# A change to a kernel

A Trainium2 kernel in Tile. Each change is traced through the code before it is run; then its result is given, and at the end why.

## The inputs

From the reference program:

~~~python
D_MODEL = 1024
BATCH = 1
SEQ = 1024
DEPTH = 2
HEAD_DIM = 64
N_HEADS = D_MODEL // HEAD_DIM
N_KV_HEADS = 4
GROUP = N_HEADS // N_KV_HEADS
HQ = N_HEADS * HEAD_DIM
HKV = N_KV_HEADS * HEAD_DIM
N_A_LAYERS = DEPTH // 2
N_B_LAYERS = DEPTH - N_A_LAYERS
SWA_WINDOW = 128
Q_BLOCK = 128
N_BRANCH = 3
CMP_LEN = 32
CMP_STRIDE = 16
CMP_HIDDEN = 256
SEL_BLOCK = 64
SEL_TOP = 8
SEL_FORCE_LOCAL = 2
SEL_CHUNK = 32
NSA_WINDOW = 512
NUM_BUCKETS = 32
MAX_DISTANCE = 128
EPS = 1e-6
NEG = -1e30
FORCE_BONUS = 1e6
A_IN = 2 * HQ + 2 * HKV
B_IN = HQ + N_BRANCH * N_HEADS + N_BRANCH * HQ
kernel_name = "yoco_swa_sink_nsa_hybrid"
_drawn_inputs = setup_inputs
def setup_inputs(seed: int = 0) -> dict:
    key = jax.random.key(seed)
    ks = jax.random.split(key, 24)
    f32 = jnp.float32
    nrm = lambda k, shape, s: jax.random.normal(k, shape, f32) * s
    return {
        "x": nrm(ks[0], (BATCH, SEQ, D_MODEL), 1.0),
        "rel_table": nrm(ks[1], (NUM_BUCKETS, N_HEADS), 0.5),
        "a_norm": 1.0 + nrm(ks[2], (N_A_LAYERS, D_MODEL), 0.02),
        "a_w_in": nrm(ks[3], (N_A_LAYERS, D_MODEL, A_IN), D_MODEL ** -0.5),
        "a_q_gain": 1.0 + nrm(ks[4], (N_A_LAYERS, HEAD_DIM), 0.02),
        "a_k_gain": 1.0 + nrm(ks[5], (N_A_LAYERS, HEAD_DIM), 0.02),
        "a_sink": nrm(ks[6], (N_A_LAYERS, N_HEADS), 1.0),
        "a_w_out": nrm(ks[7], (N_A_LAYERS, HQ, D_MODEL), HQ ** -0.5),
        "kv_norm": 1.0 + nrm(ks[8], (D_MODEL,), 0.02),
        "kv_w": nrm(ks[9], (D_MODEL, 2 * N_BRANCH * HKV), D_MODEL ** -0.5),
        "kv_k_gain": 1.0 + nrm(ks[10], (N_BRANCH, HEAD_DIM), 0.02),
        "cmp_k_pos": nrm(ks[11], (CMP_LEN, HEAD_DIM), 0.1),
        "cmp_k_w1": nrm(ks[12], (CMP_LEN * HEAD_DIM, CMP_HIDDEN), (CMP_LEN * HEAD_DIM) ** -0.5),
        "cmp_k_w2": nrm(ks[13], (CMP_HIDDEN, HEAD_DIM), CMP_HIDDEN ** -0.5),
        "cmp_v_pos": nrm(ks[14], (CMP_LEN, HEAD_DIM), 0.1),
        "cmp_v_w1": nrm(ks[15], (CMP_LEN * HEAD_DIM, CMP_HIDDEN), (CMP_LEN * HEAD_DIM) ** -0.5),
        "cmp_v_w2": nrm(ks[16], (CMP_HIDDEN, HEAD_DIM), CMP_HIDDEN ** -0.5),
        "b_norm": 1.0 + nrm(ks[17], (N_B_LAYERS, D_MODEL), 0.02),
        "b_w_in": nrm(ks[18], (N_B_LAYERS, D_MODEL, B_IN), D_MODEL ** -0.5),
        "b_q_gain": 1.0 + nrm(ks[19], (N_B_LAYERS, HEAD_DIM), 0.02),
        "b_w_out": nrm(ks[20], (N_B_LAYERS, HQ, D_MODEL), HQ ** -0.5),
    }
def setup_inputs(seed=0):
    import zlib
    import numpy as np
    out = dict(_drawn_inputs(seed))
    spreads = {}
    factors = {'a_norm': 8.0,
     'a_q_gain': 8.0,
     'a_k_gain': 8.0,
     'a_sink': 7.599,
     'kv_norm': 8.0,
     'kv_k_gain': 8.0,
     'cmp_k_pos': 8.0,
     'cmp_v_pos': 13.44,
     'b_norm': 8.0,
     'b_q_gain': 8.0}
    for name, (base, spread) in spreads.items():
        noise = np.random.default_rng([zlib.crc32(name.encode()), seed]).standard_normal(out[name].shape)
        drawn = base * np.exp(spread * noise) if base else spread * noise
        out[name] = __import__('jax').numpy.asarray(drawn.astype(out[name].dtype))
    for name, factor in factors.items():
        out[name] = (out[name] * factor).astype(out[name].dtype)
    return out
~~~

## The kernel

This version passes the check below. Parts that the changes do not touch are left out, as marked.

~~~python
import math
from contextlib import ExitStack
import numpy as np
import concourse.bass as bass
import concourse.tile as tile
from concourse import mybir
from concourse._compat import with_exitstack
F32 = mybir.dt.float32
F32R = mybir.dt.float32r
I32 = mybir.dt.int32
AF = mybir.ActivationFunctionType
ALU = mybir.AluOpType
# ... lines 13 to 15 left out
P = 128
S = 1024
D = 1024
NT = S // P
KC = D // P
NH = 16
NKV = 4
GRP = NH // NKV
HD = 64
# ... lines 25 to 27 left out
VW = 512
VOFF = 144
HW = 273
QW = 1072
CW = 268
ENC = 2048
def _bcast(ap, n, axis):
    shape = list(ap.shape)
    return ap.unsqueeze(axis).to_broadcast(shape[:axis] + [n] + shape[axis:])
def weave(lists):
    order = sorted(((k + 0.5) / len(x), z, k) for z, x in enumerate(lists) for k in range(len(x)))
    for _, z, k in order:
        lists[z][k]()
def pipeline(units):
    depth = len(units[0])
    for t in range(len(units) + depth - 1):
        weave([units[t - s][s] for s in range(depth - 1, -1, -1) if 0 <= t - s < len(units)])
class Trunk:
# ... lines 46 to 49 left out
        self.turn = 0
        self.small = ctx.enter_context(tc.tile_pool(name="small", bufs=1))
        self.st = ctx.enter_context(tc.tile_pool(name="st", bufs=3))
        self.ps = ctx.enter_context(tc.tile_pool(name="ps", bufs=4, space=PSUM))
        self.dram = ctx.enter_context(tc.tile_pool(name="dram", bufs=1, space=DRAM))
    def mm(self, name):
        return self.ps.tile([P, 512], F32, tag="mm", name=name)
    def tp(self, name):
        return self.ps.tile([P, 512], F32, tag="tp", name=name, bufs=2)
    def ob(self, name):
        return self.ps.tile([P, 512], F32, tag="ob", name=name, bufs=2)
    def copy(self, out, in_):
        self.flip ^= 1
        if self.flip:
            self.nc.scalar.copy(out, in_)
        else:
            self.nc.vector.tensor_copy(out, in_)
# ... lines 67 to 69 left out
        v.tensor_scalar(x, ss, scale, EPS, op0=ALU.mult, op1=ALU.add)
# ... lines 71 to 75 left out
        for _ in range(3):
# ... lines 77 to 80 left out
    def split(self, hi, lo, src, scale=None, lo_engine=None):
        nc = self.nc
        if scale is None:
            nc.scalar.copy(hi, src)
            (lo_engine or nc.vector).tensor_tensor(lo, src, hi.bitcast(F32), op=ALU.subtract)
        else:
            nc.scalar.activation(hi, src, AF.Copy, scale=scale)
            nc.vector.scalar_tensor_tensor(
                lo, src, scale, hi.bitcast(F32), op0=ALU.mult, op1=ALU.subtract
            )
    def load_w(self, w, c0, n, name, kt=8, r0=0):
        out = []
        for q in range(kt // 4):
            stg = self.wp.tile([P, 4, CW], F32, tag="stage", name=f"sg_{name}_{q}", bufs=2)
            self.nc.sync.dma_start(
                stg[:, :, :n],
# ... lines 97 to 103 stand in the diff
        h, o = divmod(i, 4)
        mm = self.nc.tensor.matmul
        for k in range(KC):
            xh, xl = (xt[h][:, z, k, o * P : (o + 1) * P] for z in (0, 1))
            wh, wl = (w[k // 4][:, z, k % 4, :n] for z in (0, 1))
            mm(ps[:, :n], xh, wh, start=(k == 0), stop=False)
            mm(ps[:, :n], xh, wl, start=False, stop=False)
            mm(ps[:, :n], xl, wh, start=False, stop=(k == KC - 1))
    def proj_feat(self, ps, xt, h, w, c):
        mm = self.nc.tensor.matmul
        for k in range(KC):
            xh, xl = (xt[h][:, z, k, :] for z in (0, 1))
            wh, wl = (w[k // 4][:, z, k % 4, c : c + P] for z in (0, 1))
            mm(ps, wh, xh, start=(k == 0), stop=False)
            mm(ps, wl, xh, start=False, stop=False)
# ... lines 119 to 146 stand in the diff
        self.valid0 = c[:, 2 * P + 64 : 2 * P + 65]
# ... lines 148 to 186 stand in the diff
        src = bass.AP(
            tensor=self.vecd.tensor, offset=self.vecd.offset, ap=[[1, P], [VW, NH], [1, HW]]
        )
        self.nc.sync.dma_start(h, src)
        return h
    def headnorm(self, pool, raw, nh, name):
        sq = pool.tile([P, nh * HD], F32, tag="sq", name=f"sq_{name}", bufs=1)
        self.nc.gpsimd.tensor_tensor(sq[:, : nh * HD], raw, raw, op=ALU.mult)
        ss = self.st.tile([P, NH], F32, tag="hs", name=f"hs_{name}")
        self.nc.vector.tensor_reduce(
            ss[:, :nh], sq[:, : nh * HD].rearrange("p (h d) -> p h d", d=HD), axis=AX.X, op=ALU.add
        )
        return self.rsqrt(ss[:, :nh], nh, 1.0 / HD, name)
    def dup(self, pool, raw, rs, nh, name, db=2):
        kd = pool.tile([P, 4, 2, HD], F32, tag="dup", name=f"dup_{name}", bufs=db)
        src = _bcast(raw.rearrange("p (h d) -> p h d", d=HD), 2, 2)
# ... lines 203 to 218 stand in the diff
            dst[HD:], src[HD:], gain[HD:], dst[HD:].bitcast(F32), op0=ALU.mult, op1=ALU.subtract
        )
    def query_tile(self, pool, raw, rs, h, gain, name):
        nc = self.nc
        kd = self.dup(pool, raw[:, h * 256 : (h + 1) * 256], rs[:, 4 * h : 4 * h + 4], 4, name, 1)
# ... lines 224 to 232 left out
    def pv_steps(self, pool, get, v, h, blocks, name):
# ... lines 234 to 236 left out
        def transpose(j):
            _, p = get()
            t = self.tp(f"pt_{name}_{j}")
            for z, g in enumerate((0, 2, 1, 3)):
                nc.tensor.transpose(t[:, z * P : (z + 1) * P], p[:, g, j * P : (j + 1) * P], self.ident)
            pt = pool.tile([P, 512], F32, tag="pt", name=f"pts_{name}_{j}", bufs=4)
            self.evac(pt, t)
            pts[j] = pt
        def product(j):
            o, _ = get()
            pt = pts.pop(j)
            for z in (0, 1):
                nc.tensor.matmul(
                    o[z * HD : (z + 1) * HD, :256],
                    v[:, blocks[j], h * HD : (h + 1) * HD],
                    pt[:, z * 256 : (z + 1) * 256],
                    start=(j == 0),
                    stop=(j == n - 1),
                )
        def step(j):
            def run():
                if j < n:
                    transpose(j)
                if j:
                    product(j - 1)
# ... lines 262 to 268 stand in the diff
            self.nc.vector.tensor_copy(out, in_)
    def z_chunk(self, pool, xt, w, c, ud, name):
        nc = self.nc
        for h in range(2):
            ps = self.mm(f"z_{name}_{h}")
            self.proj_feat(ps, xt, h, w, c)
            t = pool.tile([P, 512], F32, tag="zt", name=f"zt_{name}_{h}", bufs=2)
            nc.scalar.activation(t, ps, AF.Tanh, scale=0.5)
            u = pool.tile([P, 512], F32, tag="zu", name=f"zu_{name}_{h}", bufs=2)
            nc.vector.scalar_tensor_tensor(u, t, 1.0, ps, op0=ALU.add, op1=ALU.mult)
# ... lines 279 to 301 stand in the diff
        )
    def layer_a(self, qg):
        nc, tc, a = self.nc, self.tc, self.a
        self.uza = self.dram.tile([NT, NKV, P, 2, P], F32, name="uza")
        kv = tc.tile_pool(name="akv", bufs=1)
        kvp = kv.__enter__()
        kst = kvp.tile([P, NKV, S], F32R, name="akst")
        v = kvp.tile([P, NT, NKV * HD], F32, name="av")
        rs = []
# ... lines 311 to 339 stand in the diff
                for i in range(NT):
                    ps = self.mm(f"aq_{c}_{i}")
                    self.proj_tok(ps, xt, i, w, 256)
                    self.copy(q[i][:, c * 256 : (c + 1) * 256], ps[:, :256])
            for i in range(NT):
# ... lines 345 to 352 left out
        gt = []
        with tc.tile_pool(name="a2", bufs=2, side="right") as p2:
            dd = p2.tile([P, NH, 2 * P], F32, name="dda", bufs=1)
            with tc.tile_pool(name="hk", bufs=1, side="right") as ph:
# ... lines 357 to 369 left out
    def attn_a(self, pool, i, h, q, rs, kst, v, dd, gt, qg):
# ... lines 371 to 373 left out
        b0 = max(0, i - 1)
# ... lines 375 to 380 left out
            def run():
                if j == 0:
                    c["p"] = pool.tile([P, GRP, 256], F32, tag="p", name=f"p_{nm}", bufs=3)
                    c["mx"] = self.st.tile([P, GRP], F32, tag="mx", name=f"mx_{nm}")
                p, mx = c["p"], c["mx"]
                s = self.mm(f"s_{nm}_{j}")
                for z in range(2):
                    g = 2 * j + z
                    out = s[:, z * 256 : z * 256 + n]
                    self.qk(out, c["q"], g, kst[:, h, b0 * P : b0 * P + n])
                    nc.vector.tensor_tensor_reduce(
                        p[:, g, :n], out, dd[:, 4 * h + g, 256 - n :], 1.0, NEG, ALU.add, ALU.max, mx[:, g : g + 1]
                    )
# ... lines 394 to 400 left out
            es = self.st.tile([P, GRP], F32, tag="es", name=f"es_{nm}")
# ... lines 402 to 407 left out
        def scale():
            p, es, sums = c["p"], c["es"], c["sums"]
            nc.vector.tensor_tensor(sums, sums, es, op=ALU.add)
            r = self.st.tile([P, GRP], F32, tag="r", name=f"r_{nm}")
            nc.vector.reciprocal(r, sums)
            nc.vector.tensor_scalar(r, r, 0.5, None, op0=ALU.mult)
            for g in range(GRP):
                self.weigh(p[:, g, :n], r[:, g : g + 1], n, g < 2)
        def get():
            if "o" not in c:
                c["o"] = self.ob(f"o_{nm}")
            return c["o"], c["p"]
        def close():
            if gt[i] is None:
                gt[i] = qg.tile([P, KC, P], F32, tag="qg", name=f"ag_{i}")
# ... lines 423 to 425 left out
        pv = self.pv_steps(pool, get, v, h, list(range(b0, i + 1)), nm)
        return [[prep], [scores(0), scores(1), soft, scale], pv + [close]]
    def weigh(self, p, r, n, pool):
        if pool:
            self.nc.gpsimd.tensor_tensor(p, p, r.to_broadcast([P, n]), op=ALU.mult)
        else:
            self.nc.vector.tensor_scalar(p, p, r, None, op0=ALU.mult)
    def mid(self, gt, xt, pm):
# ... lines 434 to 461 stand in the diff
        nc.sync.dma_start(pt, pos.rearrange("(m t) d -> m (t d)", t=2))
        t = self.tp(f"pos_{name}")
        nc.tensor.transpose(t[:, :16], pt, self.ident[:16, :16])
        self.split(e[:, 0, ENC : ENC + 16], e[:, 1, ENC : ENC + 16], t[:, :16])
        nc.vector.memset(e[:, :, ENC + 16 :].bitcast(F32), 0.0)
        ph = [self.mm(f"hid_{name}_{c}") for c in range(2)]
        mm = nc.tensor.matmul
        for q in range(4):
            w = self.load_w(w1, 0, 256, f"{name}w{q}", kt=4, r0=q * 512)[0]
            for c in range(2):
                for kk in range(4):
                    k = 4 * q + kk
                    eh, el = (e[:, z, k : k + 8 * 257 + 1 : 8] for z in (0, 1))
                    wh, wl = (w[:, z, kk, c * P : (c + 1) * P] for z in (0, 1))
# ... lines 476 to 479 left out
        for c in range(2):
# ... lines 481 to 484 left out
            th = pool.tile([P, 256], F32, tag="th", name=f"th_{name}_{c}", bufs=2)
            nc.scalar.activation(th, hb, AF.Tanh, scale=0.5)
            u = pool.tile([P, 256], F32, tag="cu", name=f"cu_{name}_{c}", bufs=2)
            nc.vector.scalar_tensor_tensor(u, th, 1.0, hb, op0=ALU.add, op1=ALU.mult)
            us.append(u)
# ... lines 490 to 500 stand in the diff
        for z in range(2):
            r = slice(z * HD, (z + 1) * HD)
            sv = t[r].rearrange("p (h c z) -> p z h c", h=NKV, z=2)[:, z]
            dst = [
                e[r, y, :ENC].rearrange("p (h c) -> p h c", h=NKV)[:, :, i * 64 : (i + 1) * 64] for y in (0, 1)
            ]
            self.split(dst[0], dst[1], sv)
    def shared_kv(self, xt, kp, p1):
        nc, tc, a = self.nc, self.tc, self.a
        kw = a["kv_w"]
        self.kc = kp.tile([P, NKV, HD], F32R, name="kc")
        self.vbd = kp.tile([P, NKV, P], F32, name="vbd")
        self.ks = kp.tile([P, NKV, S], F32R, name="ks")
# ... lines 514 to 528 stand in the diff
                for c in range(2):
                    nc.tensor.matmul(
# ... lines 531 to 537 stand in the diff
            t = self.tp("ckt")
            for m in range(2):
                nc.tensor.transpose(t[:, m * P : (m + 1) * P], kd[:, m].rearrange("p a d -> p (a d)"), self.ident)
            self.key_stack(self.kc, t[:, :256].rearrange("p (h c) -> p h c", h=NKV), self.kg[0])
            us, w2 = self.compress(p1, a["cmp_v_w1"], a["cmp_v_w2"], a["cmp_v_pos"], es[1], "cv")
# ... lines 543 to 550 left out
                        )
            nc.vector.memset(self.vbd, 0.0)
            for z in range(2):
                r = slice(z * HD, (z + 1) * HD)
# ... lines 555 to 574 stand in the diff
        rs, gates = [], []
        for c in range(4):
            w = self.load_w(w_in, c * CW, CW, f"bq{c}")
            for i in range(NT):
# ... lines 579 to 584 stand in the diff
            nc.vector.tensor_copy(k, r)
            rs.append(k)
            gl = self.small.tile([P, 3, NH], F32, tag="gl", name=f"gl_{i}", bufs=NT)
            gf = gl.rearrange("p b h -> p (b h)")
            nc.scalar.activation(gf, q[i][:, D:], AF.Tanh, scale=0.5)
            nc.vector.tensor_scalar(gf, gf, 0.25, 0.25, op0=ALU.mult, op1=ALU.add)
            gates.append(gl)
        self.uzb = self.dram.tile([NT, NKV, P, 6, P], F32, name="uzb")
        for b in range(3):
            for c in range(4):
                w = self.load_w(w_in, QW + b * D + c * 256, 256, f"bz{b}{c}")
                for z in range(2):
                    self.z_chunk(p1, xt, w, z * P, self.uzb[:, c, :, 2 * b + z, :], f"b{b}{c}{z}")
        return q, rs, gates
    def branch(self, pool, nm, h, q, kst, v, b0, i, gate, near, far, tag, width, done):
        nc = self.nc
        nb = i - b0 + 1
        banks = [nb] if nb <= 4 else [nb // 2, nb - nb // 2]
        n = nb * P
        c = {"reg": 0}
        def scores(g):
            def run():
# ... lines 607 to 638 left out
        def soft():
            negm = self.st.tile([P, GRP], F32, tag="negm", name=f"negm_{nm}")
            nc.vector.tensor_reduce(negm, c["mx"][:, :, : c["reg"]], axis=AX.X, op=ALU.max, negate=True)
            c["sums"] = self.st.tile([P, GRP], F32, tag="sums", name=f"sums_{nm}")
            for g in range(GRP):
                self.softmax_rows(c["p"], n, negm, g, c["sums"])
        def scale():
            r = self.st.tile([P, GRP], F32, tag="r", name=f"r_{nm}")
# ... lines 647 to 653 stand in the diff
            return c["o"], c["p"]
        pv = self.pv_steps(pool, get, v, h, list(range(b0, i + 1)), nm)
        return [scores(g) for g in range(GRP)] + [soft], [scale], pv + [lambda: done(c["o"])]
    def attn_b(self, pool, i, h, q, rs, gates, gt, qg):
        nc = self.nc
        nm = f"b{i}_{h}"
        hs = slice(4 * h, 4 * h + 4)
# ... lines 661 to 666 left out
        def cmp_scores():
# ... lines 668 to 670 left out
            c["pc"] = pc = pool.tile([P, GRP, HD], F32, tag="pc", name=f"pc_{nm}", bufs=2)
# ... lines 672 to 678 left out
        def cmp_soft():
            pc = c["pc"]
            sums = self.st.tile([P, GRP], F32, tag="sums", name=f"sumc_{nm}")
            nc.vector.tensor_reduce(sums, pc, axis=AX.X, op=ALU.add)
            r = self.st.tile([P, GRP], F32, tag="r", name=f"rc_{nm}")
# ... lines 684 to 690 stand in the diff
            nc.vector.scalar_tensor_tensor(pf, pc, TINY, pc, op0=ALU.is_ge, op1=ALU.mult)
            ic = self.st.tile([P, 1 + HD], F32, tag="ic", name=f"ic_{nm}")
            nc.vector.memset(ic[:, :1], 0.0)
            nc.vector.tensor_reduce(ic[:, 1:], pf.rearrange("p g c -> p c g"), axis=AX.X, op=ALU.add)
            sc = self.st.tile([P, 16], F32, tag="sc", name=f"sc_{nm}")
# ... lines 696 to 706 left out
            m4 = sel[:, j0 : j0 + 4].unsqueeze(1).unsqueeze(3).to_broadcast([P, GRP, 4, HD])
            for g in range(GRP):
                nc.gpsimd.tensor_tensor(
                    ns[:, g].rearrange("p (b k) -> p b k", k=HD), near[:, g].rearrange("p (b k) -> p b k", k=HD),
# ... lines 711 to 717 stand in the diff
            for j in range(2):
                nc.tensor.transpose(
                    t[:, j * P : (j + 1) * P], c["pc"][:, 2 * j : 2 * j + 2, :].rearrange("p g c -> p (g c)"), self.ident
                )
            c["pt"] = pt = pool.tile([P, 512], F32, tag="pt", name=f"ptsc_{nm}", bufs=4)
            self.evac(pt[:, :256], t[:, :256])
        def cmp_v():
            oc = self.ob(f"oc_{nm}")
            nc.tensor.matmul(oc[:, :256], self.vbd[:, h, :], c["pt"][:, :256], start=True, stop=True)
            if gt[i] is None:
                gt[i] = qg.tile([P, KC, P], F32, tag="qg", name=f"bg_{i}")
            c["acc"] = gt[i][:, 2 * h : 2 * h + 2, :]
            nc.vector.tensor_tensor(c["acc"], pair(oc), c["uz"][:, 0:2, :], op=ALU.mult)
        def gated(b):
            def run(o):
                t1 = pool.tile([P, 2, P], F32, tag="t1", name=f"t{b}_{nm}", bufs=2)
                nc.vector.tensor_tensor(t1, pair(o), c["uz"][:, 2 * b : 2 * b + 2, :], op=ALU.mult)
                nc.gpsimd.tensor_tensor(c["acc"], c["acc"], t1, op=ALU.add)
            return run
        b0 = max(0, i - 4)
# ... lines 738 to 741 left out
        ws, wn, wv = self.branch(
# ... lines 743 to 745 left out
        ss, sn, sv = self.branch(
            pool, f"s{nm}", h, lambda: c["q"], self.ks, self.vs, 0, i, gates[:, 1, hs],
            lambda: near if c["sel"] is None else c["ns"], far_sel, "psl", 1024, gated(1),
        )
        first = [prep, cmp_scores, cmp_soft] + ([select] if i >= 4 else []) + [cmp_gate]
# ... lines 751 to 757 stand in the diff
        qpool = tc.tile_pool(name="qga", bufs=9)
        qg = qpool.__enter__()
        gt = self.layer_a(qg)
        xpool = tc.tile_pool(name="xt", bufs=1, side="right")
        xp = xpool.__enter__()
        xt = self.new_xt(xp, "kv")
        with tc.tile_pool(name="mid", bufs=2, side="right") as pm:
            self.mid(gt, xt, pm)
# ... lines 766 to 784 stand in the diff
        with tc.tile_pool(name="b2", bufs=2, side="right") as p2:
            self.dd = p2.tile([P, NH, 2 * P], F32, name="ddb", bufs=1)
            self.cb = p2.tile([P, NH, 120], F32, name="cb", bufs=1)
            self.winm = p2.tile([P, 2 * P], F32, name="winm", bufs=1)
            self.vs = p2.tile([P, NT, NKV * HD], F32, name="vs", bufs=1)
# ... lines 790 to 799 left out
            units = []
            for i in range(NT):
                gt.append(None)
                for h in range(NKV):
                    units.append(self.attn_b(p2, i, h, q[i], rs[i], gates[i], gt, qg))
            pipeline(units)
# ... lines 806 to 819 stand in the diff
def kernel_body(ctx: ExitStack, tc: tile.TileContext, **a):
    Trunk(ctx, tc, a).build()
def _constants():
    c = np.zeros((P, 2 * P + 65), np.float32)
# ... lines 824 to 863 left out
~~~

## The check

Each version is built for the chip and then run in the instruction-level simulator with its race detector on. The run must end, and the outputs must be finite and agree with the reference within bounds. A version can fail by a data race, a semaphore race, a deadlock, NaN or inf, wrong values, a read of memory that it has not written, or a refusal by the build. The simulator fills memory that was never written with NaN and refuses most reads of bytes that still belong to an earlier tile. Tile gives a tile its slot at its first write; tiles of one tag take their slots in the order in which the code first writes them, while other ready work may be reordered; a deadlock over slots is found when the kernel is built.

## Change 1, to the kernel above

~~~diff
--- before.py
+++ after.py
@@ -97,7 +97,7 @@
                 w[r0 + q * 512 : r0 + (q + 1) * 512, c0 : c0 + n].rearrange("(k p) n -> p k n", p=P),
             )
             sl = self.wp.tile([P, 2, 4, CW], F32R, tag="w", name=f"w_{name}_{q}", bufs=self.wbufs)
-            self.split(sl[:, 0, :, :n], sl[:, 1, :, :n], stg[:, :, :n], lo_engine=self.nc.gpsimd)
+            self.split(sl[:, 0, :, :n], sl[:, 1, :, :n], stg[:, :, :n])
             out.append(sl)
         return out
     def proj_tok(self, ps, xt, i, w, n):
@@ -119,28 +119,32 @@
             mm(ps, wh, xl, start=False, stop=(k == KC - 1))
     def norm_t(self, pool, x, rstd, g, xt, i, name):
         nc = self.nc
-        xn = pool.tile([P, D], F32, tag="xn", name=f"xn_{name}_{i}", bufs=2)
-        nc.vector.scalar_tensor_tensor(xn, x, rstd, g, op0=ALU.mult, op1=ALU.mult)
         h, o = divmod(i, 4)
-        for k in range(0, KC, 4):
-            t = self.tp(f"xt_{name}_{i}_{k}")
-            for j in range(4):
-                nc.tensor.transpose(t[:, j * P : (j + 1) * P], xn[:, (k + j) * P : (k + j + 1) * P], self.ident)
-            src = t.rearrange("p (j c) -> p j c", j=4)
-            self.split(
-                xt[h][:, 0, k : k + 4, o * P : (o + 1) * P],
-                xt[h][:, 1, k : k + 4, o * P : (o + 1) * P],
-                src,
-            )
+        def scale():
+            nc.vector.scalar_tensor_tensor(x, x, rstd, g, op0=ALU.mult, op1=ALU.mult)
+        def turn(k):
+            def run():
+                t = self.tp(f"xt_{name}_{i}_{k}")
+                for j in range(4):
+                    nc.tensor.transpose(t[:, j * P : (j + 1) * P], x[:, (k + j) * P : (k + j + 1) * P], self.ident)
+                src = t.rearrange("p (j c) -> p j c", j=4)
+                self.split(
+                    xt[h][:, 0, k : k + 4, o * P : (o + 1) * P],
+                    xt[h][:, 1, k : k + 4, o * P : (o + 1) * P],
+                    src,
+                )
+            return run
+        return [scale, turn(0), turn(4)]
     def new_xt(self, pool, name):
         return [pool.tile([P, 2, KC, 512], F32R, tag="xt", name=f"xt_{name}_{h}", bufs=2) for h in range(2)]
     def sumsq(self, pool, x, ss, name):
-        junk = pool.tile([P, D], F32, tag="xn", name=f"jk_{name}", bufs=2)
-        self.nc.scalar.activation(junk, x, AF.Square, accum_out=ss)
+        junk = pool.tile([P, D], F32, tag="jk", name=f"jk_{name}", bufs=1)
+        self.nc.scalar.activation(junk[:, : x.shape[-1]], x, AF.Square, accum_out=ss)
     def constants(self):
         nc, a, sm = self.nc, self.a, self.small
+        dma = nc.gpsimd.dma_start
         c = sm.tile([P, 2 * P + 64 + 1], F32, name="consts")
-        nc.sync.dma_start(c, a["consts"])
+        dma(c, a["consts"])
         self.ident = c[:, :P]
         self.tri = c[:, P : 2 * P]
         self.force = c[:, 2 * P : 2 * P + 64].rearrange("p (t j) -> p t j", t=4)
@@ -148,39 +152,37 @@
         def halves(src, name, mul=None):
             t = sm.tile([P, 1], F32, name=name)
             for z in (0, 1):
-                nc.sync.dma_start(t[z * HD : (z + 1) * HD, :], src.rearrange("(d o) -> d o", o=1))
+                dma(t[z * HD : (z + 1) * HD, :], src.rearrange("(d o) -> d o", o=1))
             if mul is not None:
                 nc.vector.tensor_scalar(t, t, mul, None, op0=ALU.mult)
             return t
+        self.ak = halves(a["a_k_gain"][0], "ak")
         self.aq = halves(a["a_q_gain"][0], "aq", 0.125)
-        self.ak = halves(a["a_k_gain"][0], "ak")
         self.bq = halves(a["b_q_gain"][0], "bq", 0.125)
         self.kg = [halves(a["kv_k_gain"][b], f"kg{b}") for b in range(3)]
-        tmp = self.tc.tile_pool(name="ctmp", bufs=1, side="right")
-        sm = tmp.__enter__()
-        tb = sm.tile([32, NH], F32, name="tb")
-        nc.sync.dma_start(tb, a["rel_table"])
-        oh = sm.tile([32, VW], F32, name="oh")
-        nc.sync.dma_start(oh, a["onehot"])
+    def bias_vectors(self, tmp):
+        nc, a = self.nc, self.a
+        dma = nc.gpsimd.dma_start
+        tb = tmp.tile([32, NH], F32, name="tb", bufs=1)
+        dma(tb, a["rel_table"])
+        oh = tmp.tile([32, VW], F32, name="oh", bufs=1)
+        dma(oh, a["onehot"])
+        sk = tmp.tile([P, 2, NH], F32, name="sk", bufs=1)
+        dma(sk[:, 0, :], a["a_sink"][0].partition_broadcast(P))
+        dma(sk[:, 1, :], a["rel_table"][31].partition_broadcast(P))
         pv = self.mm("pvec")
         nc.tensor.matmul(pv[:NH, :], tb, oh, start=True, stop=True)
-        vec = sm.tile([NH, VW], F32, name="vec")
-        self.nc.vector.tensor_copy(vec, pv[:NH, :])
-        nc.vector.tensor_scalar(
-            vec[:, VOFF:], vec[:, VOFF:], vec[:, VW - 1 : VW], None, op0=ALU.subtract
-        )
+        vec = tmp.tile([NH, VW], F32, name="vec", bufs=1)
+        nc.vector.tensor_copy(vec, pv[:NH, :])
+        nc.vector.tensor_scalar(vec[:, VOFF:], vec[:, VOFF:], vec[:, VW - 1 : VW], None, op0=ALU.subtract)
         nc.vector.memset(vec[:, :VOFF], NEG)
         self.vecd = self.dram.tile([NH, VW], F32, name="vecd")
-        nc.sync.dma_start(self.vecd, vec)
-        sk = sm.tile([P, 2, NH], F32, name="sk")
-        nc.sync.dma_start(sk[:, 0, :], a["a_sink"][0].partition_broadcast(P))
-        nc.sync.dma_start(sk[:, 1, :], a["rel_table"][31].partition_broadcast(P))
+        dma(self.vecd, vec)
         self.sink = self.small.tile([P, NH], F32, name="sink")
         nc.vector.tensor_tensor(self.sink, sk[:, 0, :], sk[:, 1, :], op=ALU.subtract)
-        tmp.__exit__(None, None, None)
     def gain(self, pool, src, name):
         g = pool.tile([P, D], F32, tag="gain", name=name, bufs=1)
-        self.nc.sync.dma_start(g, src.partition_broadcast(P))
+        self.nc.gpsimd.dma_start(g, src.partition_broadcast(P))
         return g
     def hankel(self, pool, tag="hank", bufs=1):
         h = pool.tile([P, NH, HW], F32, tag=tag, name="hank", bufs=bufs)
@@ -203,16 +205,20 @@
         sc = rs.unsqueeze(2).unsqueeze(3).to_broadcast([P, nh, 2, HD])
         self.nc.gpsimd.tensor_tensor(kd[:, :nh], src, sc, op=ALU.mult)
         return kd
-    def key_tile(self, pool, ps, kst, gain, i, name):
-        nc = self.nc
-        raw = pool.tile([P, NKV * HD], F32, tag="kraw", name=f"kr_{name}_{i}", bufs=2)
-        nc.scalar.copy(raw, ps[:, : NKV * HD])
-        rs = self.headnorm(pool, raw, NKV, f"{name}_{i}")
-        kd = self.dup(pool, raw, rs, NKV, f"{name}_{i}")
-        t = self.tp(f"kt_{name}_{i}")
-        for h in range(NKV):
-            nc.tensor.transpose(t[:, h * P : (h + 1) * P], kd[:, h].rearrange("p a d -> p (a d)"), self.ident)
-        self.key_stack(kst[:, :, i * P : (i + 1) * P], t.rearrange("p (h c) -> p h c", h=NKV), gain)
+    def key_tile(self, pool, get, kst, gain, i, name):
+        nc = self.nc
+        c = {}
+        def norm():
+            c["raw"] = raw = pool.tile([P, NKV * HD], F32, tag="kraw", name=f"kr_{name}_{i}", bufs=3)
+            nc.scalar.copy(raw, get())
+            rs = self.headnorm(pool, raw, NKV, f"{name}_{i}")
+            c["kd"] = self.dup(pool, raw, rs, NKV, f"{name}_{i}")
+        def turn():
+            t = self.tp(f"kt_{name}_{i}")
+            for h in range(NKV):
+                nc.tensor.transpose(t[:, h * P : (h + 1) * P], c["kd"][:, h].rearrange("p a d -> p (a d)"), self.ident)
+            self.key_stack(kst[:, :, i * P : (i + 1) * P], t.rearrange("p (h c) -> p h c", h=NKV), gain)
+        return norm, turn
     def key_stack(self, dst, src, gain):
         self.nc.scalar.activation(dst, src, AF.Copy, scale=gain)
         self.nc.vector.scalar_tensor_tensor(
@@ -262,7 +268,7 @@
             return run
         return [step(j) for j in range(n + 1)]
     def evac(self, out, in_):
-        self.turn = (self.turn + 1) % 4
+        self.turn = (self.turn + 1) % 8
         if self.turn:
             self.nc.scalar.copy(out, in_)
         else:
@@ -279,23 +285,40 @@
             nc.sync.dma_start(
                 ud[4 * h : 4 * h + 4].rearrange("t p c -> p t c"), u.rearrange("p (t c) -> p t c", t=4)
             )
-    def out_proj(self, pool, w, name, gt, done, gb=2):
+    def out_proj(self, pool, w, name, gt, done):
+        units = []
+        mm = self.nc.tensor.matmul
+        ws = {}
+        def unit(half, i):
+            c = {}
+            def load():
+                if i == 0:
+                    ws[half] = [self.load_w(w, half * 512 + z * 256, 256, f"{name}_{half}_{z}") for z in range(2)]
+            def split(q):
+                def run():
+                    g = pool.tile([P, 2, 4, P], F32R, tag="gs", name=f"gs_{name}_{half}_{i}_{q}", bufs=3)
+                    self.split(g[:, 0], g[:, 1], gt[i][:, 4 * q : 4 * q + 4])
+                    c[q] = g
+                return run
+            def product(q):
+                def run():
+                    if q == 0:
+                        c["ps"] = [self.mm(f"op_{name}_{half}_{i}_{z}") for z in range(2)]
+                    for z in range(2):
+                        ps = c["ps"][z][:, :256]
+                        for k in range(4):
+                            wh, wl = (ws[half][z][q][:, y, k, :256] for y in (0, 1))
+                            gh, gl = (c[q][:, y, k] for y in (0, 1))
+                            mm(ps, gh, wh, start=(q == 0 and k == 0), stop=False)
+                            mm(ps, gh, wl, start=False, stop=False)
+                            mm(ps, gl, wh, start=False, stop=(q == 1 and k == 3))
+                return run
+            stages = done(i, half)
+            return [[load, split(0), split(1)], [product(0), product(1), lambda: stages[0](c["ps"])]] + stages[1:]
         for half in range(2):
-            ws = [self.load_w(w, half * 512 + c * 256, 256, f"{name}_{half}_{c}") for c in range(2)]
             for i in range(NT):
-                gs = pool.tile([P, 2, KC, P], F32R, tag="gs", name=f"gs_{name}_{half}_{i}", bufs=gb)
-                self.split(gs[:, 0], gs[:, 1], gt[i], lo_engine=self.nc.gpsimd)
-                pss = []
-                for c in range(2):
-                    ps = self.mm(f"op_{name}_{half}_{i}_{c}")
-                    mm = self.nc.tensor.matmul
-                    for k in range(KC):
-                        wh, wl = (ws[c][k // 4][:, z, k % 4, :256] for z in (0, 1))
-                        mm(ps[:, :256], gs[:, 0, k], wh, start=(k == 0), stop=False)
-                        mm(ps[:, :256], gs[:, 0, k], wl, start=False, stop=False)
-                        mm(ps[:, :256], gs[:, 1, k], wh, start=False, stop=(k == KC - 1))
-                    pss.append(ps)
-                done(i, half, pss)
+                units.append(unit(half, i))
+        return units
     def softmax_rows(self, p, n, negm, g, sums):
         self.nc.scalar.activation(
             p[:, g, :n], p[:, g, :n], AF.Exp, bias=negm[:, g : g + 1], accum_out=sums[:, g : g + 1]
@@ -311,29 +334,47 @@
         with ExitStack() as es:
             px = es.enter_context(tc.tile_pool(name="a1x", bufs=2, side="right"))
             xt = self.new_xt(px, "a")
+            w_in = a["a_w_in"][0]
             pn = tc.tile_pool(name="a1n", bufs=2, side="right")
             p1 = pn.__enter__()
+            x = []
+            for i in range(NT):
+                t = p1.tile([P, D], F32, tag="x", name=f"x_{i}", bufs=4)
+                if i < 4:
+                    nc.sync.dma_start(t, a["x"][0, i * P : (i + 1) * P, :])
+                x.append(t)
             g = self.gain(p1, a["a_norm"][0], "ga")
-            w_in = a["a_w_in"][0]
+            self.constants()
+            wk = self.load_w(w_in, 1024, 256, "ak")
+            wv = self.load_w(w_in, 1280, 256, "av")
+            self.bias_vectors(p1)
             ss = self.small.tile([P, NT], F32, name="ssa")
-            for i in range(NT):
-                x = p1.tile([P, D], F32, tag="x", name=f"x_{i}", bufs=2)
-                nc.sync.dma_start(x, a["x"][0, i * P : (i + 1) * P, :])
-                self.sumsq(p1, x, ss[:, i : i + 1], f"a{i}")
-                r = self.rsqrt(ss[:, i : i + 1], 1, 1.0 / D, f"a{i}")
-                self.norm_t(p1, x, r, g, xt, i, "a")
+            rstd = {}
+            def unit(i):
+                c = {}
+                def stat():
+                    if i >= 4:
+                        nc.sync.dma_start(x[i], a["x"][0, i * P : (i + 1) * P, :])
+                    self.sumsq(p1, x[i], ss[:, i : i + 1], f"a{i}")
+                    rstd[i] = self.rsqrt(ss[:, i : i + 1], 1, 1.0 / D, f"a{i}")
+                def norm(j):
+                    def run():
+                        if j == 0:
+                            c["n"] = self.norm_t(p1, x[i], rstd[i], g, xt, i, "a")
+                        c["n"][j]()
+                    return run
+                def keys():
+                    c["k"] = self.mm(f"ak_{i}")
+                    self.proj_tok(c["k"], xt, i, wk, 256)
+                def values():
+                    ps = self.mm(f"av_{i}")
+                    self.proj_tok(ps, xt, i, wv, 256)
+                    self.copy(v[:, i, :], ps[:, :256])
+                kn, kt = self.key_tile(p1, lambda: c["k"][:, :256], kst, self.ak, i, "a")
+                return [[stat, norm(0)], [norm(1), norm(2)], [keys, kn, values], [kt]]
+            pipeline([unit(i) for i in range(NT)])
             pn.__exit__(None, None, None)
             p1 = es.enter_context(tc.tile_pool(name="a1", bufs=2, side="right", reuse_waits="tile"))
-            w = self.load_w(w_in, 1024, 256, "ak")
-            for i in range(NT):
-                ps = self.mm(f"ak_{i}")
-                self.proj_tok(ps, xt, i, w, 256)
-                self.key_tile(p1, ps, kst, self.ak, i, "a")
-            w = self.load_w(w_in, 1280, 256, "av")
-            for i in range(NT):
-                ps = self.mm(f"av_{i}")
-                self.proj_tok(ps, xt, i, w, 256)
-                self.copy(v[:, i, :], ps[:, :256])
             q = [qg.tile([P, QW], F32, tag="qg", name=f"aq_{i}") for i in range(NT)]
             for c in range(4):
                 w = self.load_w(w_in, c * 256, 256, f"aq{c}")
@@ -434,28 +475,45 @@
         nc, a = self.nc, self.a
         self.x1d = self.dram.tile([NT, P, D], F32, name="x1d")
         g = self.gain(pm, a["kv_norm"], "gkv")
-        ss = self.small.tile([P, NT], F32, name="ssb")
+        ss = self.small.tile([P, NT, 2], F32, name="ssb")
         self.r1 = self.small.tile([P, NT], F32, name="r1")
-        left = []
-        def done(i, half, pss):
-            if half:
-                x1 = pm.tile([P, D], F32, tag="x1", name=f"x1_{i}", bufs=2)
-                nc.gpsimd.tensor_copy(x1[:, :512], left[i])
-            else:
-                x1 = pm.tile([P, 512], F32, tag="x1h", name=f"x1h_{i}", bufs=NT)
-                left.append(x1)
-            dst = x1[:, 512:] if half else x1
-            nc.sync.dma_start(dst, a["x"][0, i * P : (i + 1) * P, half * 512 : half * 512 + 512])
-            for c in range(2):
-                s = slice(c * 256, (c + 1) * 256)
-                nc.vector.tensor_tensor(dst[:, s], pss[c][:, :256], dst[:, s], op=ALU.add)
-            if half:
-                nc.sync.dma_start(self.x1d[i], x1)
-                self.sumsq(pm, x1, ss[:, i : i + 1], f"b{i}")
-                r = self.rsqrt(ss[:, i : i + 1], 1, 1.0 / D, f"b{i}")
-                nc.vector.tensor_copy(self.r1[:, i : i + 1], r)
-                self.norm_t(pm, x1, r, g, xt, i, "kv")
-        self.out_proj(pm, a["a_w_out"][0], "ao", gt, done, gb=1)
+        left = {}
+        def done(i, half):
+            c = {}
+            def add(pss):
+                x1 = pm.tile([P, 512], F32, tag=f"x1{half}", name=f"x1_{half}_{i}", bufs=3 if half else NT)
+                nc.sync.dma_start(x1, a["x"][0, i * P : (i + 1) * P, half * 512 : half * 512 + 512])
+                for z in range(2):
+                    s = slice(z * 256, (z + 1) * 256)
+                    nc.vector.tensor_tensor(x1[:, s], pss[z][:, :256], x1[:, s], op=ALU.add)
+                nc.sync.dma_start(self.x1d[i][:, half * 512 : half * 512 + 512], x1)
+                self.sumsq(pm, x1, ss[:, i, half : half + 1], f"b{i}_{half}")
+                c["x"] = x1
+                if not half:
+                    left[i] = x1
+            def stat():
+                if half:
+                    s1 = self.st.tile([P, 1], F32, tag="s1", name=f"s1_{i}")
+                    nc.vector.tensor_tensor(s1, ss[:, i, 0:1], ss[:, i, 1:2], op=ALU.add)
+                    r = self.rsqrt(s1, 1, 1.0 / D, f"b{i}")
+                    nc.vector.tensor_copy(self.r1[:, i : i + 1], r)
+                    for y, x1 in enumerate((left[i], c["x"])):
+                        nc.vector.scalar_tensor_tensor(
+                            x1, x1, self.r1[:, i : i + 1], g[:, y * 512 : (y + 1) * 512], op0=ALU.mult, op1=ALU.mult
+                        )
+            def turn(y):
+                def run():
+                    if half:
+                        x1 = (left[i], c["x"])[y]
+                        h, o = divmod(i, 4)
+                        t = self.tp(f"xt_kv_{i}_{y}")
+                        for j in range(4):
+                            nc.tensor.transpose(t[:, j * P : (j + 1) * P], x1[:, j * P : (j + 1) * P], self.ident)
+                        dst = [xt[h][:, z, 4 * y : 4 * y + 4, o * P : (o + 1) * P] for z in (0, 1)]
+                        self.split(dst[0], dst[1], t.rearrange("p (j c) -> p j c", j=4))
+                return run
+            return [add, [stat], [turn(0), turn(1)]]
+        pipeline(self.out_proj(pm, a["a_w_out"][0], "ao", gt, done))
     def compress(self, pool, w1, w2, pos, e, name):
         nc = self.nc
         pt = pool.tile([16, P], F32, tag="pos", name=f"pos_{name}", bufs=1)
@@ -490,11 +548,12 @@
         w2t = pool.tile([P, 2, HD], F32, tag="w2", name=f"w2_{name}", bufs=2)
         nc.sync.dma_start(w2t, w2.rearrange("(c p) d -> p c d", p=P))
         return us, w2t
-    def cmp_tokens(self, pool, ps, e, i, name):
-        nc = self.nc
-        kd = pool.tile([P, 4, 2, HD], F32, tag="dup", name=f"cd_{name}_{i}", bufs=2)
-        src = _bcast(ps[:, :256].rearrange("p (h d) -> p h d", d=HD), 2, 2)
-        nc.vector.tensor_copy(kd, src)
+    def cmp_dup(self, pool, ps, i, z):
+        kd = pool.tile([P, 4, 2, HD], F32, tag="dup", name=f"cd_{z}_{i}", bufs=2)
+        self.nc.vector.tensor_copy(kd, _bcast(ps[:, :256].rearrange("p (h d) -> p h d", d=HD), 2, 2))
+        return kd
+    def cmp_tokens(self, kd, e, i, name):
+        nc = self.nc
         t = self.tp(f"ct_{name}_{i}")
         for h in range(NKV):
             nc.tensor.transpose(t[:, h * P : (h + 1) * P], kd[:, h].rearrange("p a d -> p (a d)"), self.ident)
@@ -514,15 +573,19 @@
         self.kw = kp.tile([P, NKV, S], F32R, name="kwin")
         self.vd = [self.dram.tile([P, NT, NKV * HD], F32, name=f"vd{b}") for b in range(2)]
         with tc.tile_pool(name="enc", bufs=1) as pe:
-            es = []
-            for z, name in enumerate(("ck", "cv")):
-                e = pe.tile([P, 2, ENC + 32], F32R, name=f"e_{name}")
-                w = self.load_w(kw, z * 256, 256, name)
-                for i in range(NT):
-                    ps = self.mm(f"{name}_{i}")
-                    self.proj_tok(ps, xt, i, w, 256)
-                    self.cmp_tokens(p1, ps, e, i, name)
-                es.append(e)
+            es = [pe.tile([P, 2, ENC + 32], F32R, name=f"e_{n}") for n in ("ck", "cv")]
+            ws = [self.load_w(kw, z * 256, 256, n) for z, n in enumerate(("ck", "cv"))]
+            def unit(i):
+                def proj(z):
+                    def run():
+                        ps = self.mm(f"c{z}_{i}")
+                        self.proj_tok(ps, xt, i, ws[z], 256)
+                        c[z] = self.cmp_dup(p1, ps, i, z)
+                    return run
+                c = {}
+                return [[proj(0), proj(1)], [lambda: self.cmp_tokens(c[0], es[0], i, 0), lambda: self.cmp_tokens(c[1], es[1], i, 1)]]
+            pipeline([unit(i) for i in range(NT)])
+            self.kv_chunk(kw, xt, p1, 0)
             us, w2 = self.compress(p1, a["cmp_k_w1"], a["cmp_k_w2"], a["cmp_k_pos"], es[0], "ck")
             ps = self.mm("ck2")
             for m in range(2):
@@ -531,7 +594,7 @@
                         ps[:, m * HD : (m + 1) * HD], us[c][:, m * P : (m + 1) * P], w2[:, c, :],
                         start=(c == 0), stop=(c == 1),
                     )
-            raw = p1.tile([P, NKV * HD], F32, tag="kraw", name="kr_ck", bufs=2)
+            raw = p1.tile([P, NKV * HD], F32, tag="kraw", name="kr_ck", bufs=3)
             nc.scalar.activation(raw[:, :P], ps[:, :P], AF.Copy, scale=0.5)
             rs = self.headnorm(p1, raw[:, :P], 2, "ck")
             kd = self.dup(p1, raw[:, :P], rs, 2, "ck")
@@ -555,20 +618,26 @@
                 nc.scalar.activation(
                     self.vbd[r, :, r], ps[r, :256].rearrange("p (h d) -> p h d", h=NKV), AF.Copy, scale=0.5
                 )
-        for b, kst in enumerate((self.ks, self.kw)):
-            w = self.load_w(kw, 512 + b * 512, 256, f"bk{b}")
-            for i in range(NT):
-                ps = self.mm(f"bk{b}_{i}")
-                self.proj_tok(ps, xt, i, w, 256)
-                self.key_tile(p1, ps, kst, self.kg[1 + b], i, f"b{b}")
-            w = self.load_w(kw, 768 + b * 512, 256, f"bv{b}")
-            for i in range(NT):
+    def kv_chunk(self, kw, xt, p1, b, also=()):
+        nc = self.nc
+        kst = (self.ks, self.kw)[b]
+        wk = self.load_w(kw, 512 + b * 512, 256, f"bk{b}")
+        wv = self.load_w(kw, 768 + b * 512, 256, f"bv{b}")
+        def unit(i):
+            c = {}
+            def keys():
+                c["k"] = self.mm(f"bk{b}_{i}")
+                self.proj_tok(c["k"], xt, i, wk, 256)
+            def values():
                 ps = self.mm(f"bv{b}_{i}")
-                self.proj_tok(ps, xt, i, w, 256)
+                self.proj_tok(ps, xt, i, wv, 256)
                 vt = p1.tile([P, 256], F32, tag="vt", name=f"vt{b}_{i}", bufs=2)
                 self.copy(vt, ps[:, :256])
                 nc.sync.dma_start(self.vd[b][:, i, :], vt)
-    def proj_b(self, xt, qg, p1):
+            kn, kt = self.key_tile(p1, lambda: c["k"][:, :256], kst, self.kg[1 + b], i, f"b{b}")
+            return [[keys, kn, values], [kt] + (list(also[i - 4]) if also and i >= 4 else [])]
+        pipeline([unit(i) for i in range(NT)])
+    def proj_b(self, xt, qg, p1, also):
         nc, a = self.nc, self.a
         w_in = a["b_w_in"][0]
         q = [qg.tile([P, QW], F32, tag="qg", name=f"bq_{i}") for i in range(NT)]
@@ -579,6 +648,9 @@
                 ps = self.mm(f"bq_{c}_{i}")
                 self.proj_tok(ps, xt, i, w, CW)
                 self.copy(q[i][:, c * CW : (c + 1) * CW], ps[:, :CW])
+                if c == 0 and i < 4:
+                    for step in also[i]:
+                        step()
         for i in range(NT):
             r = self.headnorm(p1, q[i][:, :D], NH, f"bq{i}")
             k = self.small.tile([P, NH], F32, tag="qrs", name=f"bqrs_{i}", bufs=NT)
@@ -647,7 +719,7 @@
             nc.vector.reciprocal(r, c["sums"])
             nc.vector.tensor_tensor(r, r, gate, op=ALU.mult)
             for g in range(GRP):
-                self.weigh(c["p"][:, g, :n], r[:, g : g + 1], n, g < 2)
+                self.weigh(c["p"][:, g, :n], r[:, g : g + 1], n, g < 3)
         def get():
             if "o" not in c:
                 c["o"] = self.ob(f"o_{nm}")
@@ -684,7 +756,7 @@
             nc.vector.reciprocal(r, sums)
             if i == 0:
                 nc.vector.tensor_scalar(r, r, self.valid0, None, op0=ALU.mult)
-            nc.vector.tensor_tensor(pc, pc, _bcast(r, HD, 2), op=ALU.mult)
+            nc.gpsimd.tensor_tensor(pc, pc, _bcast(r, HD, 2), op=ALU.mult)
         def select():
             pc = c["pc"]
             pf = pool.tile([P, GRP, HD], F32, tag="pf", name=f"pf_{nm}", bufs=1)
@@ -711,7 +783,7 @@
                     m4[:, g], op=ALU.add,
                 )
         def cmp_gate():
-            nc.vector.tensor_tensor(c["pc"], c["pc"], _bcast(gates[:, 0, hs], HD, 2), op=ALU.mult)
+            nc.gpsimd.tensor_tensor(c["pc"], c["pc"], _bcast(gates[:, 0, hs], HD, 2), op=ALU.mult)
         pair = lambda o: o[:, :256].rearrange("p (j c) -> p j c", j=2)
         def cmp_t():
             t = self.tp(f"ptc_{nm}")
@@ -751,7 +823,6 @@
         return [first, ws + ss[:1] + wn + ss[1:] + sn, [cmp_t, cmp_v] + wv + sv]
     def build(self):
         nc, tc, a = self.nc, self.tc, self.a
-        self.constants()
         wpool = tc.tile_pool(name="w", bufs=1, side="right")
         self.wp = wpool.__enter__()
         self.wbufs = 5
@@ -766,19 +837,29 @@
         qpool.__exit__(None, None, None)
         kpool = tc.tile_pool(name="bk", bufs=1)
         kp = kpool.__enter__()
+        bn = tc.tile_pool(name="bn", bufs=2, side="right", reuse_waits="tile")
+        pn = bn.__enter__()
+        g = self.gain(pn, a["b_norm"][0], "gb")
+        xtb = []
+        def norm_b(i):
+            c = {}
+            def start():
+                if not xtb:
+                    xtb.extend(self.new_xt(xp, "b"))
+                x = pn.tile([P, D], F32, tag="x", name=f"xb_{i}", bufs=2)
+                nc.sync.dma_start(x, self.x1d[i])
+                c["n"] = self.norm_t(pn, x, self.r1[:, i : i + 1], g, xtb, i, "b")
+                c["n"][0]()
+            return [start, lambda: c["n"][1](), lambda: c["n"][2]()]
+        also = [norm_b(i) for i in range(NT)]
         with tc.tile_pool(name="b1", bufs=2, side="right", reuse_waits="tile") as p1:
             self.shared_kv(xt, kp, p1)
-        with tc.tile_pool(name="bn", bufs=2, side="right", reuse_waits="tile") as p1:
-            g = self.gain(p1, a["b_norm"][0], "gb")
-            xt = self.new_xt(xp, "b")
-            for i in range(NT):
-                x = p1.tile([P, D], F32, tag="x", name=f"xb_{i}", bufs=1)
-                nc.sync.dma_start(x, self.x1d[i])
-                self.norm_t(p1, x, self.r1[:, i : i + 1], g, xt, i, "b")
+            self.kv_chunk(a["kv_w"], xt, p1, 1, also[:4])
         qpool = tc.tile_pool(name="qgb", bufs=9, reuse_waits="tile")
         qg = qpool.__enter__()
         with tc.tile_pool(name="bz", bufs=2, side="right", reuse_waits="tile") as p1:
-            q, rs, gates = self.proj_b(xt, qg, p1)
+            q, rs, gates = self.proj_b(xtb, qg, p1, also[4:])
+        bn.__exit__(None, None, None)
         xpool.__exit__(None, None, None)
         wpool.__exit__(None, None, None)
         gt = []
@@ -806,14 +887,16 @@
         with tc.tile_pool(name="wb", bufs=1, side="right", reuse_waits="tile") as self.wp, tc.tile_pool(
             name="fin", bufs=2, side="right", reuse_waits="tile"
         ) as pf:
-            def done(i, half, pss):
-                xi = pf.tile([P, 512], F32, tag="xi", name=f"xi_{half}_{i}", bufs=4)
-                nc.sync.dma_start(xi, self.x1d[i][:, half * 512 : (half + 1) * 512])
-                for c in range(2):
-                    s = slice(c * 256, (c + 1) * 256)
-                    nc.vector.tensor_tensor(xi[:, s], pss[c][:, :256], xi[:, s], op=ALU.add)
-                nc.sync.dma_start(a["out"][0, i * P : (i + 1) * P, half * 512 : (half + 1) * 512], xi)
-            self.out_proj(pf, a["b_w_out"][0], "bo", gt, done)
+            def done(i, half):
+                def add(pss):
+                    xi = pf.tile([P, 512], F32, tag="xi", name=f"xi_{half}_{i}", bufs=4)
+                    nc.sync.dma_start(xi, self.x1d[i][:, half * 512 : (half + 1) * 512])
+                    for z in range(2):
+                        s = slice(z * 256, (z + 1) * 256)
+                        nc.vector.tensor_tensor(xi[:, s], pss[z][:, :256], xi[:, s], op=ALU.add)
+                    nc.sync.dma_start(a["out"][0, i * P : (i + 1) * P, half * 512 : (half + 1) * 512], xi)
+                return [add]
+            pipeline(self.out_proj(pf, a["b_w_out"][0], "bo", gt, done))
         qpool.__exit__(None, None, None)
         kpool.__exit__(None, None, None)
 @with_exitstack
~~~

### Trace

1. Hunks in order.
   - `load_w`: low half moves from GpSimd to VectorE.
   - `norm_t`: becomes closures, scales `x` in place; tag `xn` goes.
   - `sumsq`: tag `jk`, one buffer.
   - `constants`, `bias_vectors`, `gain`: DMAs issued from GpSimd; the `ctmp` pool goes and its tiles land in the caller's pool.
   - `key_tile`: two closures, `kraw` bufs 3.
   - `evac`: modulus 8.
   - `out_proj`: pipelined units, `gs` `[P,2,4,P]` bufs 3.
   - `layer_a`: `x` bufs 4, keys and values built while pool `a1n` is open.
   - `mid`: halves `x10` (8 buffers) and `x11` (3).
   - `cmp_dup`/`cmp_tokens`, `kv_chunk`, `proj_b`: pipelined, with `also`.
   - `branch`, `cmp_soft`, `cmp_gate`: more GpSimd work.
   - `build`: `bn` opened around `b1` and `bz`.
   - Final `done`: one stage.

2. `load_w`: `tensor_tensor(lo, src, hi.bitcast(F32))` on VectorE reads SBUF `stg` and `sl` and writes SBUF. Legal.

3. Is `x` overwritten before its square sum is read? `stat` emits Square on `x[i]` into `ss`, then rsqrt, then `scale` writes `x` in place. Tile tracks the write after the read on that tile. `x[0..3]` are written by DMA up front; `x[4]` is first written in `stat` of unit 4 (trip t=4), when unit 0's transposes (trip t=1) are already emitted. The slot frees. Closed.

4. `ident` is now written inside `layer_a` by `self.constants()`, before the pipeline; `ak` likewise, before `key_tile(... self.ak ...)`. `sink` and `vecd` come from `bias_vectors(p1)` in the same function, before `hankel`. Every moved name has its writer ahead of its readers. `vecd` is read through a hand-built AP on `self.vecd.tensor`, the same tensor that the DMA writes.

5. PSUM and `key_tile`. Each unit takes `ak_i` and `av_i` in stage 2 out of four `mm` banks; `norm` copies the key bank out before `values`. `kd` (tag `dup`, 2 slots) is written in stage 2 and read in stage 3; `weave` puts the deeper list first on ties, so `kt` of unit i-1 precedes `kn` of unit i. No cycle.

6. `out_proj` across halves. Five `w` slots, four per half. At t=8, unit 8's `load` is woven after unit 7's `product(0)` and before its `product(1)`. New tile 1 takes the free slot, tiles 2 and 3 follow old z0q0 and z1q0 (read by `product(0)`), and tile 4 needs old z0q1, which `product(1)` still reads. Does `product(1)` need anything that waits behind the load? Its `gs` tile was written at t=7 and its PSUM banks were taken in `product(0)`. It is ready PE work and can run, so the slot is released. No deadlock. `gs`: three slots; when unit i's `split(0)` comes, `product(0)` and `product(1)` of unit i-1 stand before it. `mm`: two banks per unit out of four. Closed.

7. `mid`: at one trip, `add` of unit i, `stat` of i-1 and `turn` of i-2 hold three `x11` tiles; both turns (0.25, 0.75) come before `add` (0.83), so three slots suffice. The `x1d` DMA reads `x1` before `stat` scales it in place; Tile orders that pair.

8. `xtb` shares the `xt` slots. `xtb[0]` is first written in stage 1 of unit 4 (t=5) of `kv_chunk(...,1)`. `xt[0]` is last read by unit 3 at t=3. `also[0..3]` touch only half 0. `xtb[1]` is written in `proj_b` after unit 7 is finished, and the column pass i=4..7 at c=0 comes after all four of those norms. Ordered. In the `cmp` pipeline, `tokens0, proj0, tokens1, proj1` alternate over two `dup` slots, which also fits.

9. New GpSimd multiplies on `pc` and `p` have SBUF operands only, including the broadcast `r` and `gates`. Legal.

10. Space while `a1n` is open, in bytes per partition.
   - Right: `w` 5 × 8576 = 42880; `stage` 2 × 4288 = 8576; `xt` 2 × 32768 = 65536.
   - Left: `qga` 9 × 4288 = 38592; `akv` 16384 + 8192 = 24576. Subtotal 180160.
   - `a1n`: `x` 4 × 4096 = 16384; `gain` 4096; `jk` 4096; `sq` 1024; `dup` 2 × 2048 = 4096; `kraw` 3 × 1024 = 3072; `tb` 64; `oh` 2048; `vec` 2048; `sk` 128. Sum 37056.
   - Total 217216, before `small` (`consts` alone is 1284) and `st`.

   The Trainium skill's SBUF page gives 224 KiB active less 16 KiB of descriptor scratch, about 208 KiB = 212992 usable. The sum is over by 4224 bytes even without `small` and `st`. The old `a1n` held `x` 8192, `xn` 8192 and `gain` 4096, so 200640, which fits.

11. Could `qga` not count yet? Its `aq` tiles are written only after `pn.__exit__`, but the pool is entered before `akv` and outlives it, so `akv` is stacked on it. The printed lines do not show a lazier placement.

12. The `bz` phase repeats it: `kp` 35840, `qgb` 38592, `xt` 65536, `w` with `stage` 51456, `bn` 4096 + 8192, `bz` `sq` 4096 + `zt` 4096 + `zu` 4096. Sum 216000, again above 212992; without `bn` it was 203712. In `b1`, `enc` (33280) and `bn` are open together, and the listed pools with `kraw`, `dup`, `sq`, `vt` come to at least 208640 before the compress tiles, `small` and `st`.

13. Weighing: ordering, slots and operands close in every place traced. What stays open is space: two phases add up to more than the usable size, and such a fault would be met at the build, on every schedule. The doubt is whether the builder uses the full 224 KiB (229376), which would hold both. The forecast is a refusal by the build for lack of SBUF; should it fit, the riskiest access is the `xtb[0]` write over `xt[0]`, closed by the `i >= 4` condition.

Verdict before the run: the build refuses it (chance of passing: 45 in 100).

### Result

The version was refused by the build.

~~~text
ValueError: Not enough space for pool "a1n" with 36.1875 kb per partition, max_allocated=0 in MemoryType.SB. There was 24.96875 kb per partition left
  Pool allocated at kernel.py:339
  line 944, in kernel: kernel_body(tc, **args)
~~~

## Trying a fix

Step 10 found it: its `a1n` sum of 37056 bytes is the message's 36.1875 kb, against 24.96875 kb (25568 bytes) left. Step 12's `b1` and `bz` sums also exceed the implied 205728 bytes, so all three phases need shorter lifetimes or fewer buffers.

~~~diff
--- before.py
+++ after.py
@@ -210,5 +210,5 @@
         c = {}
         def norm():
-            c["raw"] = raw = pool.tile([P, NKV * HD], F32, tag="kraw", name=f"kr_{name}_{i}", bufs=3)
+            c["raw"] = raw = pool.tile([P, NKV * HD], F32, tag="kraw", name=f"kr_{name}_{i}", bufs=2)
             nc.scalar.copy(raw, get())
             rs = self.headnorm(pool, raw, NKV, f"{name}_{i}")
@@ -340,6 +340,6 @@
             x = []
             for i in range(NT):
-                t = p1.tile([P, D], F32, tag="x", name=f"x_{i}", bufs=4)
-                if i < 4:
+                t = p1.tile([P, D], F32, tag="x", name=f"x_{i}", bufs=2)
+                if i < 2:
                     nc.sync.dma_start(t, a["x"][0, i * P : (i + 1) * P, :])
                 x.append(t)
@@ -348,5 +348,4 @@
             wk = self.load_w(w_in, 1024, 256, "ak")
             wv = self.load_w(w_in, 1280, 256, "av")
-            self.bias_vectors(p1)
             ss = self.small.tile([P, NT], F32, name="ssa")
             rstd = {}
@@ -354,5 +353,5 @@
                 c = {}
                 def stat():
-                    if i >= 4:
+                    if i >= 2:
                         nc.sync.dma_start(x[i], a["x"][0, i * P : (i + 1) * P, :])
                     self.sumsq(p1, x[i], ss[:, i : i + 1], f"a{i}")
@@ -376,4 +375,5 @@
             pn.__exit__(None, None, None)
             p1 = es.enter_context(tc.tile_pool(name="a1", bufs=2, side="right", reuse_waits="tile"))
+            self.bias_vectors(p1)
             q = [qg.tile([P, QW], F32, tag="qg", name=f"aq_{i}") for i in range(NT)]
             for c in range(4):
@@ -595,5 +595,5 @@
                         start=(c == 0), stop=(c == 1),
                     )
-            raw = p1.tile([P, NKV * HD], F32, tag="kraw", name="kr_ck", bufs=3)
+            raw = p1.tile([P, NKV * HD], F32, tag="kraw", name="kr_ck", bufs=2)
             nc.scalar.activation(raw[:, :P], ps[:, :P], AF.Copy, scale=0.5)
             rs = self.headnorm(p1, raw[:, :P], 2, "ck")
@@ -638,9 +638,8 @@
             return [[keys, kn, values], [kt] + (list(also[i - 4]) if also and i >= 4 else [])]
         pipeline([unit(i) for i in range(NT)])
-    def proj_b(self, xt, qg, p1, also):
+    def proj_b(self, xt, qg, also):
         nc, a = self.nc, self.a
         w_in = a["b_w_in"][0]
         q = [qg.tile([P, QW], F32, tag="qg", name=f"bq_{i}") for i in range(NT)]
-        rs, gates = [], []
         for c in range(4):
             w = self.load_w(w_in, c * CW, CW, f"bq{c}")
@@ -652,4 +651,9 @@
                     for step in also[i]:
                         step()
+        return q
+    def gates_b(self, xt, q, p1):
+        nc, a = self.nc, self.a
+        w_in = a["b_w_in"][0]
+        rs, gates = [], []
         for i in range(NT):
             r = self.headnorm(p1, q[i][:, :D], NH, f"bq{i}")
@@ -668,5 +672,5 @@
                 for z in range(2):
                     self.z_chunk(p1, xt, w, z * P, self.uzb[:, c, :, 2 * b + z, :], f"b{b}{c}{z}")
-        return q, rs, gates
+        return rs, gates
     def branch(self, pool, nm, h, q, kst, v, b0, i, gate, near, far, tag, width, done):
         nc = self.nc
@@ -838,4 +842,6 @@
         kpool = tc.tile_pool(name="bk", bufs=1)
         kp = kpool.__enter__()
+        with tc.tile_pool(name="b1", bufs=2, side="right", reuse_waits="tile") as p1:
+            self.shared_kv(xt, kp, p1)
         bn = tc.tile_pool(name="bn", bufs=2, side="right", reuse_waits="tile")
         pn = bn.__enter__()
@@ -853,12 +859,12 @@
             return [start, lambda: c["n"][1](), lambda: c["n"][2]()]
         also = [norm_b(i) for i in range(NT)]
-        with tc.tile_pool(name="b1", bufs=2, side="right", reuse_waits="tile") as p1:
-            self.shared_kv(xt, kp, p1)
+        with tc.tile_pool(name="b1k", bufs=2, side="right", reuse_waits="tile") as p1:
             self.kv_chunk(a["kv_w"], xt, p1, 1, also[:4])
         qpool = tc.tile_pool(name="qgb", bufs=9, reuse_waits="tile")
         qg = qpool.__enter__()
+        q = self.proj_b(xtb, qg, also[4:])
+        bn.__exit__(None, None, None)
         with tc.tile_pool(name="bz", bufs=2, side="right", reuse_waits="tile") as p1:
-            q, rs, gates = self.proj_b(xtb, qg, p1, also[4:])
-        bn.__exit__(None, None, None)
+            rs, gates = self.gates_b(xtb, q, p1)
         xpool.__exit__(None, None, None)
         wpool.__exit__(None, None, None)
~~~

`a1n` falls to 23552 bytes, under 25568. `b1` closes before `bn` opens, and its printed tiles return to their old size. The query columns hold 203712 bytes with `bn`, which closes before `bz` takes its place; the limit is about 205728. Two `x` slots suffice, since unit i-2 is transposed before `stat` of unit i. The narrow margin and a scheduling fault hidden behind the space error remain the risks. Chance of passing: 77 in 100.

The patched version passed the check.

The run confirms that the space fault is gone; it was not run on a chip. The patch cures the fault for the check. It gives up two of four early `x` loads, the third `kraw` slot, `bias_vectors` ahead of the pipeline, and the `gb` load ahead of `shared_kv`. With `kraw` at 3, `a1n` would need 24576 bytes and still fit. The `b1` and `bz` hunks were not tested alone.

## Why change 1 failed

The message names `a1n` and gives its whole sum, and its bytes left fit this rule: a pool's slots are reserved whole, beside every pool still open, so `qga` counts in full although no `aq` tile has been written. Before the change `a1n` held only `x`, `xn` and `gain`, 20480 bytes. The tiles of `ctmp` were in a pool closed earlier, and the key work ran in the later pool `a1`, after `a1n` had closed.

On a chip. The build refuses this version, so no program exists and nothing reaches a chip.

The trace in hindsight. Step 10 decided it, and step 11's question is settled: `qga` counts once entered.

The open doubt of 208 or 224 KiB is settled in effect only. Step 10's other pools, 180160, plus the bytes left give 205728 beyond `small` and `st`; whatever the builder's total, 217216 exceeds that. The message's own shortfall is 11488; step 10's 4224 was counted against 212992 and left out `small` and `st`, as the step says.

Step 12's phases were never reached by a run of the failing version. They likely fail too: 216000 in `bz` and at least 208640 in `b1` exceed 205728, if `small` and `st` are the same there. In the patched version the query columns with `bn` come to 203712, `bz` without `bn` to the same sum, and `shared_kv` runs without `bn`. The hazards that steps 3 to 9 closed drew no complaint in the patched version, which keeps most of those lines.

To carry over. When a pipelining change moves work into an earlier pool or lengthens a pool's life, add up in bytes every pool open at that moment, tag by tag, including pools entered but not yet written. Where the usable size is in doubt, compare with the sum of the phases that already fit.
